# A change to a kernel

A Trainium2 kernel in raw Bass. Each change is traced through the code before it is run; then its result is given, and at the end why.

## The inputs

From the reference program:

~~~python
D_MODEL = 2048
BATCH = 1
SEQ = 256
DEPTH = 1
CTX_LEN = 256
GRID_W = 64
ATTN_HEADS = 8
ATTN_HEAD_DIM = 64
ATTN_VALUE_DIM = 2 * ATTN_HEAD_DIM
ATTN_WIDTH = ATTN_HEADS * ATTN_VALUE_DIM
QK_WIDTH = 2 * ATTN_HEADS * ATTN_HEAD_DIM
ROPE_THETA = 10000.0
Q_BLOCK = 128
POOL_WINDOWS = (2, 4, 8, 16)
POOL_GROUPS = len(POOL_WINDOWS)
POOL_WIDTH = D_MODEL // 2
POOL_GROUP_DIM = POOL_WIDTH // POOL_GROUPS
N_BRANCHES = 2
D_FF = 4 * D_MODEL
EPS = 1e-6
Q_OFF = 0
K_OFF = Q_OFF + QK_WIDTH
V_OFF = K_OFF + QK_WIDTH
P_OFF = V_OFF + ATTN_WIDTH
G_OFF = P_OFF + POOL_WIDTH
IN_WIDTH = G_OFF + N_BRANCHES * D_MODEL
DEPTH_2 = 2
N_MIXERS = 3
HEAD_DIM = 64
ROPE_DIM = HEAD_DIM // 4
ROPE_THETA_2 = 500000.0
NORM_EPS = 1e-5
A_HEADS = D_MODEL // HEAD_DIM
A_KV_HEADS = A_HEADS // 8
A_GROUP = A_HEADS // A_KV_HEADS
A_WIDTH = A_HEADS * HEAD_DIM
A_KV_WIDTH = A_KV_HEADS * HEAD_DIM
A_IN = 2 * A_WIDTH + 2 * A_KV_WIDTH
A_WINDOW = 128
A_QBLOCK = 128
B_HEADS = D_MODEL // HEAD_DIM
def setup_inputs(seed=0):
    out = dict(first_inputs(seed))
    for name, value in second_inputs(seed + 1).items():
        if name != "x":
            out[name + "_2"] = value
    return out
def setup_inputs(seed=0):
    import zlib
    import numpy as np
    out = dict(_drawn_inputs(seed))
    spreads = {}
    factors = {'q_norm_w': 4.414,
     'k_norm_w': 3.638,
     'lambda_q1': 8.0,
     'lambda_q2': 3.935,
     'norm_w_2': 8.0,
     'final_norm_w_2': 2.784,
     'a_sinks_2': 8.0,
     'b_cmp_k_pos_2': 8.0,
     'b_cmp_k_w1_2': 3.632,
     'b_cmp_k_w2_2': 3.637,
     'b_cmp_v_pos_2': 6.603}
    for name, (base, spread) in spreads.items():
        noise = np.random.default_rng([zlib.crc32(name.encode()), seed]).standard_normal(out[name].shape)
        drawn = base * np.exp(spread * noise) if base else spread * noise
        out[name] = __import__('jax').numpy.asarray(drawn.astype(out[name].dtype))
    for name, factor in factors.items():
        out[name] = (out[name] * factor).astype(out[name].dtype)
    return out
~~~

## The kernel

This version passes the check below. Parts that the changes do not touch are left out, as marked.

~~~python
from contextlib import ExitStack
import concourse.bass as bass
import concourse.mybir as mybir
import numpy as np
F32, F32R, I32 = mybir.dt.float32, mybir.dt.float32r, mybir.dt.int32
ACT = mybir.ActivationFunctionType
ALU = mybir.AluOpType
AX = mybir.AxisListType
P = 128
D = 2048
KT = D // P
NW = 512
UK = 4
L = 256
T = L // P
HEADS1, VD = 8, 128
W1 = 1024
EPS1, EPS2 = 1e-6, 1e-5
LAM_INIT = 0.8 - 0.6
HD = 64
KVG = 4
HG = 8
NC = 15
NEG = -1.0e30
B_GATES = 96
ROT = 8
PHASES = [("front", 32, 48), ("att", 32, 8), ("up", 16, 8), ("wo", 16, 4),
          ("mlp", 128, 48), ("a_in", 20, 5), ("a_z", 16, 4), ("a_out", 16, 4), ("b_att", 29, 8), ("b_z", 16, 4),
          ("b_out", 16, 4)]
UNIT, GROUP = {}, {}
UNITS = _g = 0
for _name, _nu, _ng in PHASES:
    UNIT[_name], GROUP[_name] = UNITS, _g
    UNITS, _g = UNITS + _nu, _g + _ng
FRONT = [("u", 0), ("u", 1), ("k", 0), ("k", 1), ("q", 0), ("q", 1), ("v", 0), ("v", 1)]
FRONT_COLS = {"q": 0, "k": W1, "v": 2 * W1, "u": 3 * W1}
FRONT_CONDITIONS = (1, 1, 2, 2, 2, 0, 0, 0)
FRONT_PRODUCTS = [(b, rows) for b, (name, _) in enumerate(FRONT) for rows in range(2 if name in "kv" else 1)]
CONDITIONS1 = 8
# ... lines 40 to 46 stand in the diff
        CONDITIONS_LOADED[UNIT[_name] + _i] = CONDITIONS_LOADED.get(UNIT[_name] + _i, 0) + 1
for _e in range(4):
    CONDITIONS_LOADED.update({UNIT["mlp"] + 16 * _e + _i: 1 for _i in CONDITIONS_MLP})
LOADS = CONDITIONS_FIRST * ["mod"]
for _u in range(UNITS):
    LOADS += ["plain"] + CONDITIONS_LOADED.get(_u, 0) * ["mod"]
LOAD_OF_UNIT = [n for n, kind in enumerate(LOADS) if kind == "plain"]
LOAD_OF_COND = [n for n, kind in enumerate(LOADS) if kind == "mod"]
BUILDS = [("front", 16), ("mix", 8), ("mlp", 8), ("hidden", 32),
          ("a", 8), ("b", 8)]
BUILD = {}
_b = 0
for _name, _nb in BUILDS:
    BUILD[_name] = _b
    _b += _nb
RMS = {"rows": 0, "att1": 1, "mlp": 25, "a": 27, "b": 28, "final": 29}
ATTN = {"a": {"slots": 2, "halves": 2, "slot0": 0, "round0": 0, "group0": 0, "z": "a_z", "out": "a_out"},
        "b": {"slots": 4, "halves": 1, "slot0": 16, "round0": 8, "group0": KVG, "z": "b_z", "out": "b_out"}}
ROUNDS = 8
OUT_ORDER = [(0, 0), (0, 1), (0, 2), (1, 0), (1, 1), (1, 2), (0, 3), (1, 3)] + [(n, k) for n in (2, 3) for k in range(4)]
OUT_DONE = {6: 0, 7: 1, 11: 2, 15: 3}
NEXT_ROWS = {9: (0, 1), 10: (2, 3), 13: (4, 5)}
FLAT = {n: i for i, n in enumerate(("a_k", "a_q0", "a_q1", "a_q2", "a_q3", "b_kc", "b_vc", "b_q0", "b_q1", "b_ks", "b_kw",
                                    "b_q2", "b_q3"))}
SMALL = 19
V_NORM1, V_NORM2, V_NORM_A, V_NORM_B, V_POOL, V_SUBLN, V_KPOS, V_VPOS, V_END = 0, 16, 32, 48, 64, 72, 73, 89, 105
STEPS = {0: ("turn", "b_kc"), 2: ("hidden", 0), 4: ("turn_hidden", 0), 5: ("out", 0), 6: ("turn", "b_vc"),
         7: ("turn", "b_q0"), 8: ("hidden", 1), 9: ("turn", "b_q1"), 10: ("turn_hidden", 1), 11: ("out", 1),
         12: ("turn", "b_ks"), 13: ("norm", 1), 14: ("turn", "b_kw"), 15: ("turn", "b_q2")}
def plus(base, step, i):
    return base if i is None else base + step * i
def dit_kernel(nc, a, out):
    ctx = ExitStack()
    sb = lambda n, s, d=F32: ctx.enter_context(nc.sbuf_tensor(n, s, d))
    sem = lambda n: ctx.enter_context(nc.semaphore(n))
    v3 = lambda ap, n: ap.rearrange("p (t n) -> p t n", n=n)
    raw = sb("raw", [P, 4, UK, NW])
    whi = sb("whi", [P, 2, UK, NW], F32R)
    wlo = sb("wlo", [P, 2, UK, NW], F32R)
    xhi = sb("xhi", [P, KT, L], F32R)
    xlo = sb("xlo", [P, KT, L], F32R)
    with nc.sbuf_tensor("hhi", [P, 8, L], F32R) as hhi, nc.sbuf_tensor("hlo", [P, 8, L], F32R) as hlo:
        pass
    qkv = sb("qkv", [P, 10240])
    with nc.sbuf_tensor("front", [P, 8192], F32), nc.sbuf_tensor("ghi", [P, KT, L], F32R) as ghi, \
            nc.sbuf_tensor("glo", [P, KT, L], F32R) as glo:
        pass
    with nc.sbuf_tensor("front2", [P, 12288], F32), nc.sbuf_tensor("chi", [P, 4, L], F32R) as chi, \
            nc.sbuf_tensor("clo", [P, 4, L], F32R) as clo:
        pass
    arena = sb("arena", [P, 16384])
    res, rows, big = arena[:, 0:4096], arena[:, 4096:8192], arena[:, 8192:16384]
    res3, rows3 = v3(res, D), v3(rows, D)
# ... lines 100 to 105 left out
    tab = sb("tab", [P, 768])
# ... lines 107 to 129 left out
    gates = v3(big, 2 * D)
# ... lines 131 to 135 left out
    cosw, sinw = v3(tab[:, 0:384], HD), v3(tab[:, 384:768], HD)
# ... lines 137 to 145 left out
    yacc = v3(big[:, 0:4096], D)
# ... lines 147 to 149 left out
    ga_b, gm_b = qkv[:, 4096:6144], qkv[:, 6144:8192]
    gate_sum = (qkv[:, 8192:8704], qkv[:, 8832:9344])
    hid = v3(rows[:, 0:2048], W1)
    q2, z2 = v3(big[:, 0:4096], D), v3(big[:, 4096:8192], D)
    kdup = z2[:, 0, 1024:2048].rearrange("p (t g n) -> p t g n", t=T, g=KVG)
    causal, windowed = tab[:, 0:384], tab[:, 384:640]
    cmp_mask, cmp_any = tab[:, 640:670], tab[:, 670:672]
# ... lines 157 to 169 left out
    cmp_m, cmp_s = silu_c[:, 0, 0:8], silu_c[:, 1, 0:8]
    same_head = lam[0:HG * NC, :]
    ATTN["a"].update(
        qT=queries_of(qT_a), kT=(kT_a, kT_a), gate=qkv[:, 6144:7168], half=4 * [qkv[:, 7168:8192]], norm=qkv[:, 9216:9472],
        norm_w=qkv[:, 7168:7424].rearrange("p (t n) -> p t n", t=T),
        prob=[rows[:, 1040 * n:1040 * (n + 1)] for n in range(2)], probT=(rows[:, 2080:3104], qkv[:, 8192:9216]),
        o=8 * [rows[:, 3104:3616]], v=lambda g, u, k: kv_a[:, k, 256 + g * HD:256 + (g + 1) * HD],
        masks=(causal[:, 0:P], windowed))
    half_b = [big[:, 3072:4096]] + [qT_b[:, 1024 * n:1024 * (n + 1)] for n in range(3)]
    ATTN["b"].update(
        qT=queries_of(qT_b), kT=(kTs, kTw), gate=qkv[:, 9216:10240], half=half_b, norm=tab[:, 384:640],
        norm_w=z2[:, 0, 0:256].rearrange("p (t n) -> p t n", t=T),
        prob=[rows[:, 1024 * n:1024 * (n + 1)] for n in range(2)], probT=(rows[:, 2048:3072], rows[:, 3072:4096]),
        o=[half_b[n // 2][:, 0:512] for n in range(ROUNDS)],
        v=lambda g, u, k: kv6[:, k, 768 + 512 * u + g * HD:768 + 512 * u + (g + 1) * HD],
        masks=(causal[:, 0:P], causal[:, P:3 * P]))
    kcT = z2[:, 1, 0:1024]
    blkT = z2[:, 1, 1024:1984].rearrange("p (l g c) -> p l g c", l=16, g=KVG)
    w1c = v3(rows, 256)
    w2c = qkv[:, 9216:9472].rearrange("p (w k n) -> p w k n", w=2, k=2)
    hx, hy, hz = (z2[0:60, 0, 256 * n:256 * (n + 1)] for n in range(3))
    hT, hT_wide = v3(z2[:, 0, 768:888], 60), v3(z2[:, 1, 0:960], 480)
    gT = qkv[:, 9984:10240]
    FLAT_TO = {"a_k": kT_a, "b_kc": kcT, "b_vc": kcT, "b_ks": kTs, "b_kw": kTw}
    for g in range(KVG):
        FLAT_TO[f"a_q{g}"], FLAT_TO[f"b_q{g}"] = qT_a[:, 1024 * g:1024 * (g + 1)], qT_b[:, 1024 * g:1024 * (g + 1)]
    fin_w, fin_junk = qkv[:, 3072:5120], v3(qkv[:, 5120:9216], D)
    acc = ctx.enter_context(nc.psum_tensor("acc", [P, 4, NW], F32))
    turn = ctx.enter_context(nc.psum_tensor("turn", [P, 2, NW], F32))
    aux = ctx.enter_context(nc.psum_tensor("aux", [P, 2, NW], F32))
    aux_flat = aux[:, :, :].rearrange("p b n -> p (b n)")
    turn_flat = turn[:, :, :].rearrange("p b n -> p (b n)")
    raw_in = [sem(f"raw_in{i}") for i in range(4)]
    hi_ready, lo_ready = sem("hi_ready"), sem("lo_ready")
    units_used, cond_used, shared_done = sem("units_used"), sem("cond_used"), sem("shared_done")
    acc_freed = sem("acc_freed")
    turned = sem("turned")
    hi_rounded, xt_ready = sem("hi_rounded"), sem("xt_ready")
    act_chain, dve_chain = sem("act_chain"), sem("dve_chain")
    params_in, setup_turned, cols_ready = sem("params_in"), sem("setup_turned"), sem("cols_ready")
    silu_exp, modw_ready = sem("silu_exp"), sem("modw_ready")
    sumsq_ready, mean_ready, rstd_ready = sem("sumsq_ready"), sem("mean_ready"), sem("rstd_ready")
    normed = sem("normed")
    modcol_ready, modcol_taken = sem("modcol_ready"), sem("modcol_taken")
    modrow_ready, bias_in, c_in, rows_in = sem("modrow_ready"), sem("bias_in"), sem("c_in"), sem("rows_in")
    cond_ready, lam_done, sin_arg, sin_done = sem("cond_ready"), sem("lam_done"), sem("sin_arg"), sem("sin_done")
    lam_sum, half_set = sem("lam_sum"), sem("half_set")
    pool_in, pooled, pooled_copied = sem("pool_in"), sem("pooled"), sem("pooled_copied")
    slab_ready, slab_turned, slabT_ready = sem("slab_ready"), sem("slab_turned"), sem("slabT_ready")
    scores1, max1, exp1, attn1 = sem("scores1"), sem("max1"), sem("exp1"), sem("attn1")
    attn_turned, attnT_ready, head_out, head_done = sem("attn_turned"), sem("attnT_ready"), sem("head_out"), sem("head_done")
    head_sq = sem("head_sq")
    cond_summed, ones_set = sem("cond_summed"), sem("ones_set")
    y_done, y_ready, head_turned, headT_ready, up_hi, up_ready = (sem(n) for n in (
        "y_done", "y_ready", "head_turned", "headT_ready", "up_hi", "up_ready"))
    first_rows_done, first_rows_added = sem("first_rows_done"), sem("first_rows_added")
    x_in, squared, res_done, norm_ready = (sem(n) for n in ("x_in", "squared", "res_done", "norm_ready"))
    zeroed, q_roped, sinks_set = sem("zeroed"), sem("q_roped"), sem("sinks_set")
    gT_ready, gates_turned = sem("gT_ready"), sem("gates_turned")
    weighted, final_act, final_dve = sem("weighted"), sem("final_act"), sem("final_dve")
    masks_in, roped, dup_ready, norm_set = (sem(n) for n in ("masks_in", "roped", "dup_ready", "norm_set"))
    flat_turned, flat_copied, norm_turned, norm_copied = (sem(n) for n in (
        "flat_turned", "flat_copied", "norm_turned", "norm_copied"))
    scored, topped, sink_set, exped, weighed, summed, round_summed, taken, gate_tanh, o_ready, o_hi = (sem(n) for n in (
        "scored", "topped", "sink_set", "exped", "weighed", "summed", "round_summed", "taken", "gate_tanh", "o_ready", "o_hi"))
    probs_turned = sem("probs_turned0"), sem("probs_turned1")
    probsT_ready = sem("probsT_act"), sem("probsT_dve")
    cmp_scored, cmp_topped, cmp_exped, cmp_weighed, cmp_pT_ready, v_wide_ready = (sem(n) for n in (
        "cmp_scored", "cmp_topped", "cmp_exped", "cmp_weighed", "cmp_pT_ready", "v_wide_ready"))
    cmp_w_in, blk_ready, hid_ready = (sem(n) for n in ("cmp_w_in", "blk_ready", "hid_ready"))
    gelu_x, gelu_arg, gelu_tanh, gelu_done, hT_turned, hT_ready, cmp_out, cmp_stored = (sem(n) for n in (
        "gelu_x", "gelu_arg", "gelu_tanh", "gelu_done", "hT_turned", "hT_ready", "cmp_out", "cmp_stored"))
    gated, fin_in, out_sent = sem("gated"), sem("fin_in"), sem("out_sent")
    def front_destination(p):
        b, rows = FRONT_PRODUCTS[p % 12]
        name, j = FRONT[b]
        return front_out[name, rows][:, :, j * NW:(j + 1) * NW]
    def front_done(eng, p):
        (quarter, n) = divmod(p, 12)
        b, rows = FRONT_PRODUCTS[n]
        if FRONT[b][0] in "kv" and rows == 0:
            before = [c for c, r in FRONT_PRODUCTS[:n] if r == 0 and FRONT[c][0] in "kv"]
            eng.wait_ge(shared_done, 4 * quarter + len(before) + 1)
        else:
            eng.wait_ge(units_used, 2 * (8 * quarter + b) + 2)
    def chained(eng, signal):
        count = [0, 0]
        def link(ins, i=None):
            count[0] += 1
            ins.then_inc(signal, 1)
            eng.wait_ge(signal, plus(count[0], count[1], i))
        def looped(per, turns):
            count[1] = per
            start = count[0]
            def end():
                assert count[0] - start == per, (count[0] - start, per)
                count[0], count[1] = start + per * turns, 0
            return end
        return link, looped
    block = ctx.enter_context(nc.Block())
    @block.sync
    def _(sp):
        count = {"load": 0, "plain": 0, "mod": 0}
        def load(kind, src, narrow=False):
            n = count["load"]
            assert LOADS[n] == kind
            count["load"], count[kind] = n + 1, count[kind] + 1
            if n >= 4:
                before = LOADS[0:n - 3]
                if before[-1] == "plain":
                    sp.wait_ge(lo_ready, 2 * before.count("plain"))
                elif before.count("mod") <= COND["sums"]:
                    sp.wait_ge(cond_used, before.count("mod"))
# ... lines 283 to 286 left out
        def load_condition():
            c = count["mod"]
            k, b = c % 4, c // 4
            if c < COND["att"]:
                c0 = (0 if b % 2 else D) + b // 2 * NW
            elif c < COND["sums"]:
                c0 = 3 * D + (b - 8) * NW
            else:
                c0 = (2 * D, 5 * D)[(b - 16) // 4] + b % 4 * NW
# ... lines 296 to 314 left out
        for h in range(HEADS1):
            for k in range(4):
                load_unit(a["w_in"][k * 512:(k + 1) * 512, 2 * D + h * NW:2 * D + (h + 1) * NW])
        for j in range(4):
            for k in range(4):
                up = (a["w_b_up"], a["w_a_up"])[k // 2]
                load_unit(up[(k % 2) * 512:(k % 2 + 1) * 512, j * NW:(j + 1) * NW])
# ... lines 322 to 331 left out
        column_blocks(a["a_w_in"], 1, c0=D)
        column_blocks(a["a_w_in"], 4)
        column_blocks(a["a_w_in"], 4, c0=D + 2 * KVG * HD)
        output_blocks(a["a_w_out"])
        column_blocks(a["b_w_in"], 3, c0=D)
        load_unit(a["b_w_in"][:, D + 6 * KVG * HD:D + 6 * KVG * HD + P], narrow=True)
        column_blocks(a["b_w_in"], 4)
        column_blocks(a["b_w_in"], 4, c0=D + 6 * KVG * HD + B_GATES)
        output_blocks(a["b_w_out"])
        assert count["load"] == len(LOADS)
        for t, half, through, n in ((0, 0, final_act, 1), (0, 1, final_act, 2), (1, 0, final_dve, 1), (1, 1, final_act, 3)):
            cols = slice(half * W1, (half + 1) * W1)
            sp.wait_ge(through, n)
            sp.dma_start(out[t * P:(t + 1) * P, cols], rows3[:, t, cols]).then_inc(out_sent, 16)
        sp.wait_ge(out_sent, 64)
    @block.gpsimd
    def _(pool):
        pool.memset(neghalf[:, :], -0.5).then_inc(half_set, 1)
        pool.dma_start(res3, a["x"].rearrange("(t p) n -> p t n", p=P)).then_inc(rows_in, 16)
        pool.dma_start(rows3, a["ctx"].rearrange("(t p) n -> p t n", p=P)).then_inc(rows_in, 16)
        small = [
            (sel[:, :], a["c_sel"]),
            (vec2[V_NORM1:V_NORM2, :], a["norm_attn_w"].rearrange("(r n) -> r n", n=P)),
            (vec2[V_NORM2:V_NORM_A, :], a["norm_mlp_w"].rearrange("(r n) -> r n", n=P)),
            (vec2[V_NORM_A:V_POOL, :], a["norm_w"].rearrange("l (r n) -> (l r) n", n=P)),
            (vec2[V_POOL:V_SUBLN, :], a["pool_scale"].rearrange("(r n) -> r n", n=P)),
            (vec2[V_SUBLN:V_KPOS, :], a["subln_w"].rearrange("(r n) -> r n", n=P)),
            (vec2[V_KPOS:V_VPOS, :], a["kpos"].rearrange("(l two) d -> l (two d)", two=2)),
            (vec2[V_VPOS:V_END, :], a["vpos"].rearrange("(l two) d -> l (two d)", two=2)),
            (qkw[:, 0, :], a["q_norm_w"].partition_broadcast(P)), (qkw[:, 1, :], a["k_norm_w"].partition_broadcast(P)),
            (rcos, a["c_cos"]), (rsin, a["c_sin"]), (invf[:, 0, :], a["c_invf"]),
            (pos2[:, :], a["positions"].rearrange("(t p) -> p t", p=P)),
            (sinks[:, :], a["sinks"].partition_broadcast(P)),
        ] + [(lamv[:, n, :], a[f"lam{n}"].partition_broadcast(P)) for n in range(4)]
        assert len(small) == SMALL
        for dst, src in small:
            slow = {"allow_slow_non_contiguous": True} if dst.dtype == I32 else {}
            pool.dma_start(dst, src, **slow).then_inc(params_in, 16)
        pool.wait_ge(half_set, 1)
        def root_of_output(n, i=None):
            pool.wait_ge(mean_ready, plus(n + 1, 3, i))
            pool.tensor_tensor(rstd_o, mean_o, neghalf[:, 0:1], ALU.pow).then_inc(rstd_ready, 1)
        def root(n, width, i=None, per=0, first=0):
            pool.wait_ge(mean_ready, plus(n + 1, per, i))
            at = slice(first, first + width)
            pool.tensor_tensor(rstd[:, at], mean[:, at], neghalf[:, 0:width], ALU.pow).then_inc(rstd_ready, 1)
        root(RMS["rows"], 4)
        pool.wait_ge(turned, BUILD["mix"])
        pool.dma_start(band, a["c_band"]).then_inc(pool_in, 16)
        pool.wait_ge(pooled, 4)
        pool.dma_start(poolw, a["pool_w"].rearrange("g (c p) n -> p g c n", p=P)).then_inc(pool_in, 16)
        root(RMS["att1"], 12)
        with pool.Fori(0, HEADS1 - 1) as h:
            root(RMS["att1"] + 1, 12, h, 3)
            root_of_output(RMS["att1"] + 2, h)
            root_of_output(RMS["att1"] + 3, h)
        root_of_output(RMS["att1"] + 22)
# ... lines 389 to 403 stand in the diff
        for q in range(ROUNDS * at["slots"]):
            n, i = divmod(q, at["slots"])
            g, keys = n // T, (n % T + 1) * P
            if q >= 2:
                for c in range(2):
                    pool.wait_ge(probs_turned[c], q - 1)
            to = at["prob"][q % 2].rearrange("p (c u n) -> p c u n", c=2, u=2)[:, :, :, keys]
            pool.tensor_copy(to, sinks[:, g * HG + 4 * i:g * HG + 4 * i + 4].rearrange("p (u c) -> p c u", c=2)).then_inc(sink_set, 1)
        root(RMS["b"], 2)
        pool.wait_ge(gated, ROUNDS)
        for n, (w1, w2) in enumerate((("kw1", "kw2"), ("vw1", "vw2"))):
            if n:
                pool.wait_ge(hid_ready, n)
            pool.dma_start(w1c, a[w1].rearrange("(k p) n -> p k n", p=P)).then_inc(cmp_w_in, 16)
            pool.dma_start(w2c[:, n], a[w2].rearrange("(k p) n -> p k n", p=P)).then_inc(cmp_w_in, 16)
        pool.wait_ge(cmp_stored, 2)
        for g in range(KVG):
            if g:
                pool.wait_ge(round_summed, 2 * g)
            pool.tensor_tensor(v3(v_wide, HD), v_all[:, g * HD:(g + 1) * HD].unsqueeze(1).to_broadcast([HG * NC, HG, HD]),
                               same_head.unsqueeze(2).to_broadcast([HG * NC, HG, HD]), ALU.mult).then_inc(v_wide_ready, 1)
        pool.wait_ge(topped, 4 * (ATTN["b"]["slot0"] + ROUNDS * ATTN["b"]["slots"]))
        pool.dma_start(fin_w, a["final_norm_w"].partition_broadcast(P)).then_inc(fin_in, 16)
        for t in range(T):
            root(RMS["final"] + t, 1, first=t)
    @block.scalar
    def _(act):
        for signal in (head_sq, exp1):
            act.sem_inc(signal, 1)
        link, looped = chained(act, act_chain)
        def split_halves(first, n, i=None, per=0, loads=0):
            loads = loads or per
            for k, half in ((h // 2, h % 2) for h in range(first, first + n)):
                if k < UNITS:
                    n = LOAD_OF_UNIT[k]
                    if half == 0:
                        act.wait_ge(raw_in[n % 4], plus(16 * (n // 4 + 1), 4 * loads, i))
                    if k >= 2:
                        act.wait_ge(units_used, plus(2 * k - 3 + half, 2 * per, i))
                    on = slice(half * UK // 2, (half + 1) * UK // 2)
                    act.activation(whi[:, k % 2, on], raw[:, n % 4, on], ACT.Copy).then_inc(hi_ready, 1)
        def split(u, n, i=None, per=0, loads=0):
            split_halves(2 * u, 2 * n, i, per, loads)
        def group_done(last, i=None, per=0):
            act.wait_ge(units_used, plus(2 * last + 2, 2 * per, i))
        def banks(g):
            return acc[:, 2 * (g % 2):2 * (g % 2) + 2, :]
        def build(g, k, dst, scale=None, shift=None, i=None, per=0):
            bank = turn[:, g % 2, :]
            act.wait_ge(turned, plus(g + 1, per, i))
            out2 = dst[:, k:k + 2, :].rearrange("p k n -> p (k n)")
            if scale is None:
                act.activation(out2, bank, ACT.Copy).then_inc(hi_rounded, 1)
            elif shift is None:
# ... lines 458 to 471 left out
        act.dma_start(vec1[0:96, :], a["b_mod"].rearrange("(r n) -> r n", n=P)).then_inc(c_in, 16)
# ... lines 473 to 477 left out
        for i in range(4):
            if i > 0:
                act.wait_ge(sumsq_ready, i)
            act.activation(junk, arena[:, i * D:(i + 1) * D], ACT.Square, accum_out=lam[:, 4 + i:5 + i]).then_inc(sumsq_ready, 1)
# ... lines 482 to 485 left out
        def front_build(n):
# ... lines 487 to 493 left out
            if rows:
                act.wait_ge(units_used, 16 * quarter)
# ... lines 496 to 550 left out
        def round_up(g):
            src = dT[:, 2 * g:2 * g + 2, :] if g < 4 else heads[:, 2 * g - 8:2 * g - 6, :]
            act.wait_ge(units_used, 2 * (UNIT["up"] - 4 + 2 * (g // 4) + 1) + 2)
# ... lines 554 to 602 left out
        u0 = UNIT["up"]
# ... lines 604 to 608 left out
        def squares(n, group, junk, tiles=range(T)):
            cols = slice(n * NW, (n + 1) * NW)
            for t in tiles:
# ... lines 612 to 615 left out
                act.activation(junk[:, t, cols], res3[:, t, cols], ACT.Square, accum_out=sq_part[:, t, n:n + 1])\
                   .then_inc(sumsq_ready, 1)
        def build_rows(g, t, k, dst):
# ... lines 619 to 621 left out
            for n in range(4):
                on = slice(n * P, (n + 1) * P)
# ... lines 624 to 627 left out
        for n in range(4):
            split(UNIT["wo"] + 4 * n + 2, 1)
            if n == 0:
                build_mix(3)
            split(UNIT["wo"] + 4 * n + 3, 3 if n < 3 else 1)
            if n < 3:
                squares(n, GROUP["wo"] + n, rows3)
        u0 = 2 * UNIT["mlp"]
        squares(3, GROUP["wo"] + 3, rows3, (0,))
# ... lines 637 to 639 left out
        squares(3, GROUP["wo"] + 3, rows3, (1,))
# ... lines 641 to 672 left out
        def mean_squares():
            for t in range(T):
                act.activation(rows3[:, t], res3[:, t], ACT.Square, accum_out=lam[:, 6 + t:7 + t]).then_inc(sumsq_ready, 1)
# ... lines 676 to 693 left out
        for g in range(5):
# ... lines 695 to 707 left out
            if g == 0:
                act.wait_ge(norm_ready, 1)
# ... lines 710 to 772 left out
        for n in range(4):
# ... lines 774 to 782 left out
            if n == 0:
                act.wait_ge(norm_ready, 2)
# ... lines 785 to 788 left out
        def step(kind, n):
# ... lines 790 to 808 left out
            elif kind == "out":
                act.wait_ge(cmp_out, n + 1)
                if n == 0:
                    for c in range(2):
                        on = slice(c * HD, (c + 1) * HD)
# ... lines 814 to 840 left out
    def _(dve):
# ... lines 842 to 844 left out
        def split_halves(first, n, i=None, per=0):
            for k, half in ((h // 2, h % 2) for h in range(first, first + n)):
                if k < UNITS:
                    on = slice(half * UK // 2, (half + 1) * UK // 2)
# ... lines 849 to 853 left out
        def group_done(last, i=None, per=0):
            dve.wait_ge(units_used, plus(2 * last + 2, 2 * per, i))
# ... lines 856 to 874 left out
        def mean_of_blocks(t, sums, eps):
            dve.wait_ge(sumsq_ready, sums)
            link(dve.tensor_reduce(mean[:, t:t + 1], sq_part[:, t:t + 1], AX.X, ALU.add))
            dve.tensor_scalar(mean[:, t:t + 1], mean[:, t:t + 1], 1.0 / D, eps, ALU.mult, ALU.add).then_inc(mean_ready, 1)
# ... lines 879 to 881 left out
        dve.tensor_scalar(mean[:, 0:4], lam[:, 4:8], 1.0 / D, EPS1, ALU.mult, ALU.add).then_inc(mean_ready, 1)
        dve.wait_ge(rstd_ready, 1)
        for i in range(4):
            part = arena[:, i * D:(i + 1) * D]
# ... lines 886 to 996 left out
            src = dT[:, 2 * g:2 * g + 2, :] if g < 4 else heads[:, 2 * g - 8:2 * g - 6, :]
            dve.tensor_tensor(xlo[:, 2 * g:2 * g + 2, :], src, xhi[:, 2 * g:2 * g + 2, :].bitcast(F32), ALU.subtract).then_inc(up_ready, 1)
        def head(h, i, last=False):
            def probabilities(t):
                dve.wait_ge(scores1, plus(t + 1, T, h))
                link(dve.tensor_reduce(lam[:, 0:2], turn[:, :, :], AX.X, ALU.max), i)
                dve.tensor_scalar(lam[:, 0:2], lam[:, 0:2], -(HD ** -0.5), None, ALU.mult).then_inc(max1, 1)
                dve.wait_ge(exp1, 1 + (plus(t + 1, T, h)))
                link(dve.reciprocal(s8[:, 0, 0:2], lam[:, 2:4]), i)
                link(dve.tensor_scalar(prob[:, 1, :], prob[:, 1, :], s8[:, 0, 1:2], lam[:, 5:6], ALU.mult, ALU.mult), i)
                dve.scalar_tensor_tensor(prob[:, 0, :], prob[:, 0, :], s8[:, 0, 0:1], prob[:, 1, :], ALU.mult, ALU.subtract)\
                   .then_inc(attn1, 1)
            def output(t):
                root = RMS["att1"] + (2 if last else 3) + t
                dve.wait_ge(head_sq, 1 + (plus(t + 1, T, h)))
                link(dve.tensor_tensor_reduce(out=osq, in0=orow[:, t, :], in1=orow[:, t, :], scale=1.0, scalar=0.0, op0=ALU.mult,
                                              op1=ALU.add, accum_out=mean_o), i)
                dve.tensor_scalar(mean_o, mean_o, 1.0 / VD, EPS1, ALU.mult, ALU.add).then_inc(mean_ready, 1)
                dve.wait_ge(rstd_ready, plus(root, 3, h))
                ins = dve.tensor_scalar(orow[:, t, :], orow[:, t, :], rstd_o, 1.0 - LAM_INIT, ALU.mult, ALU.mult)
                if t == 0:
                    link(ins, i)
                else:
                    ins.then_inc(head_done, 1)
            split(u0 + 2, 1, h, 4)
            probabilities(0)
            split(u0 + 3, 1, h, 4)
            if not last:
                dve.wait_ge(slab_turned, 1 + plus(1, 1, h))
                mean_squares(h + 1, i)
            probabilities(1)
            split(u0 + 4, 1, h, 4)
            output(0)
            dve.wait_ge(attn_turned, plus(2, T, h))
            if not last:
                prepare(h + 1, i, plus(RMS["att1"] + 2, 3, h))
            else:
                for g in range(4):
                    low_up(g)
            split(u0 + 5, 1, h, 4)
            output(1)
            dve.wait_ge(modcol_ready, 1 + plus(CONDITIONS1 + 1, 1, h))
            dve.tensor_copy(modcol[:, bass.ds(h * 8, 8)], acc[:, 3, 0:8]).then_inc(modcol_taken, 1)
        with dve.Fori(0, HEADS1 - 1) as h:
            end = looped(14, HEADS1 - 1)
            head(h, h)
            end()
        head(HEADS1 - 1, None, last=True)
        for g in range(4, 7):
            low_up(g)
        dve.wait_ge(modcol_taken, 1 + CONDITIONS1 + 8)
        link(dve.tensor_tensor(scale_x[:, :], mc[:, 0, 16:32], cols1[:, 64:80], ALU.add))
        link(dve.scalar_tensor_tensor(scale_x[:, :], scale_x[:, :], 1.0, cols2[:, V_NORM2:V_NORM2 + KT], ALU.add, ALU.mult))
# ... lines 1050 to 1057 stand in the diff
        def build_mix(i):
            for g in (2 * i, 2 * i + 1):
                build(BUILD["mix"] + g, mix_tile(2 * g), ghi, glo, lambda k: 0.5)
        def sum_rows(total, c, k, tiles, i=None):
            n = LOAD_OF_COND[c]
            if tiles[0] == 0:
                dve.wait_ge(raw_in[n % 4], plus(16 * (n // 4 + 1), 80, i))
            for kk in tiles:
                kt = UK * k + kk
                x = cflat[:, 2 * kt:2 * kt + 1]
                if kt == 0:
                    ins = dve.tensor_scalar(total, raw[:, n % 4, kk], x, None, ALU.mult)
                else:
                    ins = dve.scalar_tensor_tensor(total, raw[:, n % 4, kk], x, total, ALU.mult, ALU.add)
                if kk < UK - 1:
                    link(ins, i)
            if tiles[-1] == UK - 1:
                ins.then_inc(cond_summed, 1)
                dve.wait_ge(cond_summed, plus(c - COND["sums"] + 1, 4, i))
        def split_and_sum(u, c):
            for half in range(2):
                split_halves(2 * u + half, 1)
                sum_rows(gate_sum[c // 4 % 2], COND["sums"] + c, c % 4, (2 * half, 2 * half + 1))
        for i in range(4):
            u0 = UNIT["up"] + 4 * i
            cols = slice(i * NW, (i + 1) * NW)
            ga = (slice(D + i * NW, D + (i + 1) * NW), slice(i * NW, (i + 1) * NW))
            def gated_sum(n, dst):
                for t in range(T):
                    ins = dve.scalar_tensor_tensor(dst[:, t, :], gates[:, t, ga[n]], 1.0, acc[:, 2 * n + t, :], ALU.add, ALU.mult)
                return ins
            split_and_sum(u0 + 2, 2 * i)
            split(u0 + 3, 1)
            gated_sum(0, upa).then_inc(acc_freed, 1)
            if i > 0:
                build_mix(i - 1)
            split_and_sum(u0 + 4, 2 * i + 1)
            group_done(u0 + 3)
# ... lines 1096 to 1102 stand in the diff
                if i in SUMMED_WITH:
                    split_and_sum(UNIT["wo"] + i, SUMMED_WITH[i])
                else:
                    split(UNIT["wo"] + i, 1)
            block(4 * n + 2)
            if n == 0:
                build_mix(3)
            block(4 * n + 3)
            if n < 3:
                block(4 * n + 4)
                split_halves(2 * (u0 + 5), 1)
            add_condition(n)
            dve.wait_ge(modcol_taken, 1 + CONDITIONS1 + 8 + n + 1)
            cols = slice(n * NW, (n + 1) * NW)
# ... lines 1117 to 1128 stand in the diff
            dve.wait_ge(rstd_ready, RMS["mlp"] + t + 1)
            dve.tensor_scalar(rows3[:, t, part], res3[:, t, part], rstd[:, t:t + 1], None, ALU.mult).then_inc(normed, 1)
        def build_rows(g, t, k):
            tok = slice(t * P, (t + 1) * P)
            dve.wait_ge(hi_rounded, BUILD["mlp"] + g + 1)
            dve.tensor_tensor(xlo[:, k:k + 4, tok], v3(mtmp[:, g % 2, :], P), xhi[:, k:k + 4, tok].bitcast(F32), ALU.subtract)\
               .then_inc(xt_ready, 1)
        dve.wait_ge(first_rows_done, 1)
        add_rows(0).then_inc(first_rows_added, 1)
        mean_of_blocks(0, 4 + 4 * T - 1, EPS1)
        norm_rows(0, 0)
        norm_rows(0, 1)
        split_halves(2 * UNIT["mlp"], 1)
        norm_rows(0, 2)
        norm_rows(0, 3)
        group_done(UNIT["wo"] + 15)
        add_rows(1).then_inc(acc_freed, 1)
        build_rows(0, 0, 0)
        split_halves(2 * UNIT["mlp"] + 1, 1)
        mean_of_blocks(1, 4 + 4 * T, EPS1)
        split_halves(2 * UNIT["mlp"] + 2, 1)
        norm_rows(1, 0)
        build_rows(1, 0, 4)
        norm_rows(1, 1)
        split_halves(2 * UNIT["mlp"] + 3, 1)
        build_rows(2, 1, 0)
        norm_rows(1, 2)
        build_rows(3, 1, 4)
        norm_rows(1, 3)
        for g in range(4, 8):
            build(BUILD["mlp"] + g, 2 * g, xhi, xlo, shift=True)
            if g < 6:
                split_halves(2 * UNIT["mlp"] + g, 1)
        norm_a = lambda k: cols2[:, V_NORM_A + k:V_NORM_A + k + 1]
        norm_b = lambda k: cols2[:, V_NORM_B + k:V_NORM_B + k + 1]
        def quarter(e, u0, g0, b0, s0, last=False, conditions=False):
            def split_with_condition(u, k):
                for half in range(2):
                    split_halves(2 * u + half, 1, e, 16)
                    if conditions:
                        sum_rows(cond_sum[:, bass.ds(e * NW, NW)], COND["mlp"] + k, k, (2 * half, 2 * half + 1), e)
            def square(n):
                dve.wait_ge(acc_freed, plus(g0 + n + 1, 6, e))
                part = hid[:, :, n * NW:(n + 1) * NW]
                dve.tensor_tensor(part, part, part, ALU.mult).then_inc(squared, 1)
            def hidden(g):
                build(b0 + g, 2 * g, hhi, hlo, i=e, per=4)
            split(u0 + 3, 2, e, 16)
            split_with_condition(u0 + 5, 0)
            square(0)
            if last:
                add_condition(4)
                add_condition(5)
# ... lines 1182 to 1193 left out
            for n in range(4):
# ... lines 1195 to 1203 left out
                cols = slice(n * NW, (n + 1) * NW)
                part = yacc[:, :, cols]
# ... lines 1206 to 1208 left out
                if last:
                    dve.wait_ge(modcol_taken, 1 + CONDITIONS1 + 16)
                    dve.wait_ge(acc_freed, g0 + 2 + n + 1)
                    link(dve.tensor_tensor(part, part, bc(gm_b[:, cols].unsqueeze(1), [P, T, NW]), ALU.mult))
                    dve.tensor_tensor(res3[:, :, cols], res3[:, :, cols], part, ALU.add).then_inc(res_done, 1)
            if not last:
                split(u0 + 18, 1, e, 16)
        def norms(n, root):
            dve.wait_ge(sumsq_ready, 4 + 4 * T + T * n)
            dve.tensor_scalar(mean[:, 0:T], lam[:, 6:8], 1.0 / D, EPS2, ALU.mult, ALU.add).then_inc(mean_ready, 1)
# ... lines 1219 to 1221 left out
            dve.tensor_scalar(norm_half[:, :], rstd[:, 0:T], 0.5, None, ALU.mult).then_inc(norm_ready, 1)
# ... lines 1223 to 1265 left out
        def attention(name):
# ... lines 1267 to 1322 left out
            def outputs_low(n):
                g, t = divmod(n, T)
                tiles, tok = slice(4 * g, 4 * g + 4), slice(t * P, (t + 1) * P)
# ... lines 1326 to 1378 left out
        def add_output(name, n, tiles=slice(0, T)):
            part = res3[:, tiles, n * NW:(n + 1) * NW]
            return dve.tensor_tensor(part, banks(GROUP[name] + n)[:, tiles], part, ALU.add)
        dve.wait_ge(masks_in, 16)
# ... lines 1383 to 1396 left out
        def step(kind, n):
            if kind == "turn" and n in ("b_kc", "b_vc"):
# ... lines 1399 to 1401 left out
                for half in range(2):
                    on = slice(half * HD, (half + 1) * HD)
# ... lines 1404 to 1441 left out
        for i in range(3, 16):
            split(UNIT["b_out"] + i + 2, 1)
            if i in OUT_DONE and i < 15:
# ... lines 1445 to 1447 left out
                cols = slice(n * NW, (n + 1) * NW)
                dve.wait_ge(acc_freed, GROUP["b_out"] + n + 1)
                dve.tensor_tensor(rows3[:, :, cols], res3[:, :, cols], bc(fin_w[:, cols].unsqueeze(1), [P, T, NW]), ALU.mult)
        cols = slice(3 * NW, 4 * NW)
        for t in range(T):
            if t == 0:
                dve.wait_ge(first_rows_done, 2)
                add_output("b_out", 3, slice(0, 1)).then_inc(first_rows_added, 1)
                dve.wait_ge(first_rows_added, 2)
            else:
                group_done(UNIT["b_out"] + 15)
                add_output("b_out", 3, slice(1, 2)).then_inc(acc_freed, 1)
                dve.wait_ge(acc_freed, GROUP["b_out"] + 4)
            dve.tensor_tensor(rows3[:, t, cols], res3[:, t, cols], fin_w[:, cols], ALU.mult).then_inc(weighted, 1)
# ... lines 1462 to 1466 left out
    def _(pe):
        for signal, n in ((modcol_ready, 1), (slab_turned, 1)):
            pe.sem_inc(signal, n)
        def multiply(u, k, k_units, bank0, k_first=0, hi=xhi, lo=xlo, i=None, per=0, tiles=range(UK), used=True, tile=lambda kt: kt,
                     rows=range(T)):
            for kk in tiles:
# ... lines 1473 to 1476 left out
                for t in rows:
                    bank = acc[:, bank0 + t, :]
                    tok = slice(t * P, (t + 1) * P)
# ... lines 1480 to 1483 left out
                if kk % 2 == 1 and used:
                    mm.then_inc(units_used, 1)
# ... lines 1486 to 1519 left out
        def front_rows(n):
            quarter, src, pair = n // 4, (res3, rows3)[n // 2 % 2], n % 2
# ... lines 1522 to 1631 left out
        for h in range(HEADS1):
# ... lines 1633 to 1637 left out
            def scores(t):
                pe.wait_ge(exp1, 1 + (plus(t, T, h)))
                for c in range(2):
                    on = slice(c * HD, (c + 1) * HD)
# ... lines 1642 to 1685 left out
        pe.wait_ge(acc_freed, GROUP["up"])
        u0, g0 = UNIT["up"], GROUP["up"]
# ... lines 1688 to 1694 left out
        def turn_mix(i):
            pe.wait_ge(acc_freed, GROUP["up"] + 2 * i + 2)
# ... lines 1697 to 1710 left out
        u0, g0 = UNIT["wo"], GROUP["wo"]
# ... lines 1712 to 1755 left out
        def quarter(e, u0, g0, b0, s0, first=False, last=False):
            def hidden(pairs):
                turn_rows(b0, hid, pairs, i=e, per=4,
                          ready=lambda g: pe.wait_ge(squared, plus(s0 + g // 2 + 1, 2, e)))
# ... lines 1760 to 1779 left out
            for n in range(1, 4):
                pe.wait_ge(acc_freed, plus(g0 + 1 + n, 6, e))
                for k in range(2):
                    multiply(u0 + 8 + 2 * n + k, k, 2, 2 * (n % 2), 0, hhi, hlo, e, 16)
                    if last and k == 0:
                        turn_rows("a", res3, (2 * n - 2, 2 * n - 1), ready=lambda g: pe.wait_ge(res_done, g // 2 + 1))
# ... lines 1786 to 1806 left out
        for g in range(5):
            pe.wait_ge(acc_freed, g0 + g - 1)
            for k in range(4):
# ... lines 1810 to 1812 left out
                if g == 0 and k == 0:
                    turn_rows("a", res3, (6, 7), ready=lambda g: pe.wait_ge(res_done, 4))
# ... lines 1815 to 1819 left out
        def multiply_gate(u, k, tiles):
            for kk in tiles:
# ... lines 1822 to 1824 left out
                for c in range(4):
                    bank = acc[:, 2 + c // 2, c % 2 * L:(c % 2 + 1) * L]
                    cols = slice(c * P, (c + 1) * P)
                    pe.matmul(bank, whi[:, u % 2, kk, cols], xhi[:, kt, :], start=kt == 0 and c % 2 == 0, stop=False,
                              skip_group_check=True)
                    pe.matmul(bank, wlo[:, u % 2, kk, cols], xhi[:, kt, :], start=False, stop=False, skip_group_check=True)
                    mm = pe.matmul(bank, whi[:, u % 2, kk, cols], xlo[:, kt, :], start=False, stop=kt == KT - 1,
                                   skip_group_check=True)
                if kk % 2 == 1:
                    mm.then_inc(units_used, 1)
# ... lines 1835 to 1837 left out
        def attention(name):
# ... lines 1839 to 1853 left out
            def scores(q):
# ... lines 1855 to 1861 left out
                for u in range(2):
                    j = 2 * i + u if name == "a" else i
                    for c in range(2):
                        on = slice(c * HD, (c + 1) * HD)
# ... lines 1866 to 1963 left out
        for i in range(3, 16):
            output("a_out", i)
            if i in NEXT_ROWS:
                turn_rows("b", res3, NEXT_ROWS[i], ready=through)
        u0, g1 = UNIT["b_att"], GROUP["b_att"]
        for n in range(3):
            pe.wait_ge(acc_freed, g1 + n - 1)
            for k in range(4):
# ... lines 1972 to 1974 left out
                if n == 0 and k == 0:
                    turn_rows("b", res3, (6, 7), ready=through)
# ... lines 1977 to 1980 left out
        for kt in range(KT):
            if kt % 8 == 0:
                pe.wait_ge(lo_ready, 2 * u + 1 + kt // 8)
            cols = slice(kt % 4 * P, (kt % 4 + 1) * P)
            for n, (w, x) in enumerate(((whi, xhi), (wlo, xhi), (whi, xlo))):
                mm = pe.matmul(acc[:, gates_bank, 0:L], w[:, u % 2, kt // 4, cols], x[:, kt, :], start=kt == 0 and n == 0,
                               stop=kt == KT - 1 and n == 2, skip_group_check=True)
            if kt % 8 == 7:
                mm.then_inc(units_used, 1)
# ... lines 1990 to 2041 left out
def shape_constants():
# ... lines 2043 to 2058 left out
    for n, pos in enumerate((tok // 64, tok % 64)):
        ang = pos.astype(f)[:, None] * inv[None, :]
        c, s = np.cos(ang).reshape(T, P, 16), np.sin(ang).reshape(T, P, 16)
        for tiles in (slice(0, 2), slice(2, 4)):
# ... lines 2063 to 2076 left out
    return {"c_ident": np.eye(P, dtype=f), "c_sel": sel, "c_band": np.ascontiguousarray(band),
            "c_cos": np.ascontiguousarray(cos.transpose(1, 0, 2)), "c_sin": np.ascontiguousarray(sin.transpose(1, 0, 2)),
            "c_invf": np.ascontiguousarray(np.broadcast_to(invf, (P, ROT))), "c_masks": masks}
NAMES = {
    "x": "x", "c": "c", "ctx": "ctx", "c_ctx": "c_ctx", "w_mod": "w_mod", "b_mod": "b_mod", "norm_attn_w": "norm_attn_w",
# ... lines 2082 to 2088 left out
def kernel(**inputs):
# ... lines 2090 to 2101 left out
    out = nc.dram_tensor("out_y", (L, D), F32, kind="ExternalOutput").ap()
    dit_kernel(nc, aps, out)
    r = run_bass_kernel_spmd(nc, [{f"in_{n}": x for n, x in arrays.items()}], core_ids=[0])
    return r.results[0]["out_y"].reshape(1, L, D)
~~~

## The check

Each version is built for the chip and then run in the instruction-level simulator with its race detector on. The run must end, and the outputs must be finite and agree with the reference within bounds. A version can fail by a data race, a semaphore race, a deadlock, NaN or inf, wrong values, a read of memory that it has not written, or a refusal by the build. The simulator fills memory that was never written with NaN and refuses most reads of bytes that still belong to an earlier tile. The race detector takes semaphore waits and drains, with what follows from them, as order. Queue order serves between TensorE's matmuls and transposes, except in the row-tile case below; on another engine it does not order a compute instruction's write after an earlier compute instruction's read, whatever the distance. It also counts as data races, when nothing orders them, two engines on one PSUM bank and 32-partition quadrant, reads included; two matmuls from different row tiles of one tiling mode into one bank and quadrant; and two Pool instructions in which different Q7 cores both read or both write the same 16 partitions, the cores being counted from each operand's start partition. A wait on an engine's compute instruction covers its earlier compute instructions. Most reads of SBUF or PSUM bytes last written under another tensor's name are refused, padding included.

## Change 1, to the kernel above

~~~diff
--- before.py
+++ after.py
@@ -40,7 +40,7 @@
 COND = {"front": 0, "att": 32, "sums": 64, "mlp": 80}
 CONDITIONS_FIRST = 8
 CONDITIONS_AT = [n for _ in range(3) for n in FRONT_CONDITIONS] + 8 * [0] + 32 * [1]
-CONDITIONS_UP, CONDITIONS_WO, CONDITIONS_MLP = (1, 3, 5, 7, 9, 11, 13, 15), (1, 2, 3, 5, 6, 7, 9, 10), (4, 6, 11, 13)
+CONDITIONS_UP, CONDITIONS_WO, CONDITIONS_MLP = (1, 3, 5, 7, 9, 11, 13, 15), (2, 3, 5, 6, 7, 9, 10, 11), (4, 6, 11, 13)
 CONDITIONS_LOADED = {u + 2: n for u, n in enumerate(CONDITIONS_AT)}
 for _name, _at in (("up", CONDITIONS_UP), ("wo", CONDITIONS_WO)):
     for _i in _at:
@@ -389,15 +389,20 @@
         root_of_output(RMS["att1"] + 23)
         pool.wait_ge(modcol_taken, 1 + CONDITIONS1 + 8)
         pool.memset(ones, 1.0).then_inc(ones_set, 1)
+        pool.wait_ge(acc_freed, GROUP["up"] + 4)
         pool.dma_start(ga_b, a["b_mod"][2 * D:3 * D].partition_broadcast(P)).then_inc(bias_in, 16)
-        pool.dma_start(gm_b, a["b_mod"][5 * D:6 * D].partition_broadcast(P)).then_inc(bias_in, 16)
-        pool.dma_start(tab[:, 0:672], a["c_masks"]).then_inc(masks_in, 16)
         pool.wait_ge(acc_freed, GROUP["wo"])
-        pool.dma_start(res3, a["x"].rearrange("(t p) n -> p t n", p=P)).then_inc(x_in, 16)
+        for n in range(4):
+            cols = slice(n * NW, (n + 1) * NW)
+            if n:
+                pool.wait_ge(units_used, 2 * (UNIT["wo"] + 4 * n - 2))
+            pool.dma_start(res3[:, :, cols], a["x"].rearrange("(t p) n -> p t n", p=P)[:, :, cols]).then_inc(x_in, 16)
         for t in range(T):
             root(RMS["mlp"] + t, 1, first=t)
         pool.wait_ge(xt_ready, BUILD["hidden"])
         pool.memset(yacc, 0.0).then_inc(zeroed, 1)
+        pool.dma_start(gm_b, a["b_mod"][5 * D:6 * D].partition_broadcast(P)).then_inc(bias_in, 16)
+        pool.dma_start(tab[:, 0:672], a["c_masks"]).then_inc(masks_in, 16)
         root(RMS["a"], 2)
         at = ATTN["a"]
         pool.wait_ge(sinks_set, 1)
@@ -1050,8 +1055,8 @@
         dve.tensor_tensor(shift_x[:, :], mc[:, 0, 0:16], cols1[:, 48:64], ALU.add).then_inc(cond_ready, 1)
         low_up(7)
         def add_condition(b):
-            if b == 0:
-                dve.wait_ge(bias_in, 32)
+            if b % 4 == 0:
+                dve.wait_ge(bias_in, 16 * (b // 4 + 1))
             dve.wait_ge(modcol_ready, 1 + CONDITIONS1 + 8 + b + 1)
             part = (ga_b, gm_b)[b // 4][:, (b % 4) * NW:(b % 4 + 1) * NW]
             dve.tensor_tensor(part, aux[:, 1 if b < 4 else b % 2, :], part, ALU.add).then_inc(modcol_taken, 1)
@@ -1096,7 +1101,7 @@
             link(gated_sum(1, upb))
             dve.tensor_tensor(rows3[:, :, cols], upa, upb, ALU.add).then_inc(acc_freed, 1)
             split(u0 + 5, 1)
-        SUMMED_WITH = {2: 8, 3: 9, 4: 10, 6: 11, 7: 12, 8: 13, 10: 14, 11: 15}
+        SUMMED_WITH = {3: 8, 4: 9, 6: 10, 7: 11, 8: 12, 10: 13, 11: 14, 12: 15}
         for n in range(4):
             u0 = UNIT["wo"] + 4 * n
             def block(i):
@@ -1117,12 +1122,13 @@
             if n < 3:
                 group_done(u0 + 3)
                 link(dve.tensor_tensor(gated_out, banks(n), bc(ga_b[:, cols].unsqueeze(1), [P, T, NW]), ALU.mult))
-                if n == 0:
-                    dve.wait_ge(x_in, 16)
+                dve.wait_ge(x_in, 16 * (n + 1))
                 dve.tensor_tensor(res3[:, :, cols], res3[:, :, cols], gated_out, ALU.add).then_inc(acc_freed, 1)
                 split_halves(2 * (u0 + 5) + 1, 1)
         def add_rows(t):
             link(dve.tensor_tensor(gated_out[:, t, :], banks(3)[:, t, :], ga_b[:, cols], ALU.mult))
+            if t == 0:
+                dve.wait_ge(x_in, 64)
             return dve.tensor_tensor(res3[:, t, cols], res3[:, t, cols], gated_out[:, t, :], ALU.add)
         def norm_rows(t, n):
             part = slice(n * NW, (n + 1) * NW)
~~~

### Trace

1. The hunks in order.
   - `CONDITIONS_WO`: the units of `wo` after which a condition slab is loaded into `raw`. The count stays at eight.
   - Pool: `ga_b` now waits for `acc_freed` at `GROUP["up"] + 4`. The load of x into `res3` becomes four column loads on `x_in`. `gm_b` and `tab[:, 0:672]` move after `pool.memset(yacc, ...)`.
   - `add_condition`: waits on `bias_in` 16 for b=0 and 32 for b=4.
   - `SUMMED_WITH`: units 3, 4, 6, 7, 8, 10, 11, 12 take sums 8 to 15.
   - Vector: waits on `x_in` at 16, 32, 48 for n=0, 1, 2, and 64 in `add_rows(0)`.

2. Slab loads against their sums. `LOADS` places a slab directly after its unit. Units 2, 3, 5, 6, 7, 9, 10, 11 load and units 3, 4, 6, 7, 8, 10, 11, 12 sum, each one unit later. The old pairs, 1→2, 2→3, 3→4, 5→6, 6→7, 7→8, 9→10, 10→11, keep the same distance. `LOAD_OF_COND` is recomputed from `LOADS`, the total is unchanged, and the later loads with a period of 80 keep their positions. This closes.

3. Is sum 15 reached at all? `block(i)` is called for 2, 3, 4, 6, 7, 8, 10, 11, 12, 14, 15. Units 5, 9 and 13 go through `split_halves`. Unit 12 is `block(4 * n + 4)` at n=2, so all eight keys are visited. `add_condition(2)` needs sums 8 to 11, made at units 3, 4, 6 and 7, and `add_condition(3)` needs 12 to 15, the last at unit 12, before n=3. The TensorE lines that turn `gate_sum` into `aux` are left out. Moving the sums later keeps them before their consumers on Vector. No cycle shows in the printed lines.

4. `ga_b` and `gm_b`. `ga_b` is waited for at 16 by `add_condition(0)` in `wo`. `acc_freed` at `GROUP["up"] + 4` is reached inside the `up` phase, with no need of `bias_in`. Can `gm_b` fill the count for that wait? It is issued after `pool.wait_ge(xt_ready, BUILD["hidden"])`, which is 16+8+8 = 32 builds. The mlp builds on Vector follow all of `wo` and so follow `add_condition(0)`. The first 16 are therefore consumed before the second DMA exists. For b=4 in the last quarter the wait is 32, the total. This is ordered.

5. Placement of the moved loads. `gm_b` is `qkv[:, 6144:8192]`. `gate_sum` starts at 8192, and `hhi`/`hlo` take 2 × 8 × 256 = 4096 words at the base of `qkv`, so they end below `ga_b`. The masks are needed after `dve.wait_ge(masks_in, 16)`, after the quarters, and `root(RMS["a"], 2)` follows in Pool's own order with no dependency back. Nothing is lost here.

6. The pacing of the x loads.
   - DMA 0 follows `acc_freed` at `GROUP["wo"]`.
   - DMA 1 follows `units_used` at 2·(wo+2), meaning units wo+0 and wo+1 are done.
   - DMA 2 follows 2·(wo+6), and DMA 3 follows 2·(wo+10).
   
   Is there a deadlock? TensorE needs units 0 and 1 only for DMA 1. The second half of unit wo+5 is split on Vector after the `x_in` 16 wait, which needs only DMA 0. DMA 2 needs unit 5, whose split follows that wait. DMA 3 needs unit 9, whose second half follows the `x_in` 32 wait. No cycle closes.

7. Do all columns arrive before they are read? At n, Vector adds into `res3[:, :, cols]` after `x_in` ≥ 16(n+1). For n=3, `add_rows(0)` waits for 64, the total, and `add_rows(1)` follows it. The slices are disjoint, so the writes of different DMAs do not touch each other's bytes.

8. Does `x_in` ≥ 16 prove that DMA 0 landed? The increments come from four DMAs on one semaphore. The first wait stands after `group_done(u0 + 3)`, which is `units_used` ≥ 2·(wo+4). DMA 1 is released already at 2·(wo+2), so when Vector waits for 16, DMA 1 may already be running. Is anything between them that waits for DMA 0? Pool only runs `pool.wait_ge(units_used, ...)`, never `x_in`. TensorE's units wo+0 and wo+1 read mixed operands and weights, and their splits precede Vector's first `x_in` wait. So nothing printed orders DMA 0's completion before DMA 1's issue.

9. The skill page "DMA: Bandwidth & Descriptors" states that a DMA raises its semaphore by one from each of up to 16 engines, and that with two in flight on one semaphore the threshold of the earlier can be reached by increments of the later. It also states that placing both DMAs on the same queue or engine is no substitute for waiting on the first one's completion semaphore. With 15 increments from DMA 0 and 1 from DMA 1, Vector passes `wait_ge(x_in, 16)` and reads columns 0 to 511 while one engine's share is missing.

10. A middle trip. For n=1 the wait is 32 after `units_used` ≥ 2·(wo+8). DMA 2 is released at 2·(wo+6), before that. DMA 2 is ordered after the wait for 16 (step 6), but not after DMA 1. The same mixture is possible at 32, and again at 48 with DMA 3 released at 2·(wo+10) against group_done at 2·(wo+12). Only 64 is unambiguous.

11. Was this ambiguity present before? The old code had one x DMA with one wait at 16, and `bias_in` was waited for at its total of 32. The streaming weight loads use `raw_in[0..3]`, one per slot. So the intermediate thresholds are new.

12. Weighing. Slab order, bias order and liveness close. The fault left is `x_in` at 16, 32 and 48, where increments of DMA n and DMA n+1 can both meet one wait. The detector should name it at the semaphore. The unordered read of `res3` follows from it and could be reported as a data race instead. The forecast is a semaphore race on `x_in`, with some doubt only over how the simulator treats successive DMAs of one queue.

Verdict before the run: it fails with a semaphore race (chance of passing: 14 in 100).

### Result

The version failed with a semaphore race.

~~~text
SemaphoreRace: DVE (I-4743) waits for semaphore $161 x_in >= 16, which can be met by Pool (I-986) (incremented it to 16) and also by Pool (I-988) (incremented it to 32): on hardware the wait may pass after either.
~~~

## Trying a fix

Step 8 found this: the message's `x_in >= 16` wait on DVE can be met by Pool's I-986 (16) or I-988 (32), the first two column loads. Step 10 extends it to 32 and 48. Pool must await each load's full count before issuing the next.

~~~diff
--- before.py
+++ after.py
@@ -397,4 +397,5 @@
             if n:
                 pool.wait_ge(units_used, 2 * (UNIT["wo"] + 4 * n - 2))
+                pool.wait_ge(x_in, 16 * n)
             pool.dma_start(res3[:, :, cols], a["x"].rearrange("(t p) n -> p t n", p=P)[:, :, cols]).then_inc(x_in, 16)
         for t in range(T):
~~~

Only one column load is in flight at a time, so every increment beyond 16, 32 or 48 follows the increments that Vector's wait counted. All four columns, the pacing and the total of 64 stay. Pool's new waits need only loads already issued, so they close no cycle. The left-out consumers of `gate_sum` and later users of the moved loads could still hide a second fault, but the printed order speaks against it. Chance of passing: 87 in 100.

The patched version passed the check.

The run confirms that one column load in flight at a time removes the race; the patched version was not run on a chip. It cures the fault, giving up the overlap of adjacent loads and keeping the rest of the change. "Pool must await each load's full count" is too strong: one semaphore per load would also serve. The passing check named no other fault, and no run tested the change's other hunks alone.

## Why change 1 failed

When several DMAs raise one semaphore, a wait for a count is safe from a later increment only if that increment comes after the wait or after the increments counted. Here the next column load's increments came after neither. The message names the two loads that can meet the wait at 16, and the Trainium skill's "DMA: Bandwidth & Descriptors" says that DMAs in flight on one semaphore can fill each other's counts.

On a chip, Vector could add into columns of `res3` that have not landed, and the late write could overwrite the sum. The skill page supports harm; it was not run. The earlier kernel had one x DMA and one wait at 16, so the threshold was the total.

The trace in hindsight. The trace's forecast was right. Step 8 decided it, by setting the release at 2·(wo+2) against the wait after 2·(wo+4); step 9 supplied the counting rule and step 10 the same fault at 32 and 48. The result settles the doubt in step 12 over successive DMAs of one queue: in judging which increments meet this wait, the checker does not take queue order as completion order. It named the semaphore, not a data race on `res3`. Step 3 rests on left-out TensorE lines for `aux`, and step 8 on the Scalar engine's left-out splits of the first two `wo` units (Vector's are printed, `split_and_sum(u0 + 4, 2 * i + 1)` and `split(u0 + 5, 1)` at i=3 of `up`); the pass of the patched version is consistent with both in the simulator. The slab, bias and liveness steps closed real questions, and the patched version keeps those lines.

To carry over. When several DMAs raise one semaphore, check for each wait below the total that every increment it does not count comes after the wait or after the increments it counts; where neither holds, add one of these orders or give the DMAs separate semaphores.
